# A change to a kernel

A Trainium2 kernel in Tile. Each change is traced through the code before it is run; then its result is given, and at the end why.

## The inputs

From the reference program:

~~~python
D_MODEL = 1024
BATCH = 1
SEQ = 1024
DEPTH = 1
GRID_W = 64
CTX_LEN = 256
EPS = 1e-6
GLA_HEADS = 4
GLA_DK = D_MODEL // (2 * GLA_HEADS)
GLA_DV = D_MODEL // GLA_HEADS
GLA_WIDTH = GLA_HEADS * GLA_DV
GLA_RANK = 16
GLA_TAU = 16.0
GLA_CHUNK = 64
DIFF_DK = 64
DIFF_DV = 2 * DIFF_DK
DIFF_HEADS = D_MODEL // DIFF_DV
DIFF_WIDTH = DIFF_HEADS * DIFF_DV
Q_BLOCK = 128
ROPE_BASE = 10000.0
ROPE_AXIS_DIM = DIFF_DK // 2
IN_SIZES = (GLA_HEADS * GLA_DK, GLA_HEADS * GLA_DK, GLA_WIDTH, GLA_WIDTH, 2 * GLA_RANK,
            DIFF_HEADS * 2 * DIFF_DK, DIFF_HEADS * 2 * DIFF_DK, DIFF_WIDTH, DIFF_WIDTH,
            D_MODEL, D_MODEL)
IN_WIDTH = sum(IN_SIZES)
kernel_name = 'hybrid_gla_diffattn_gated_parallel_block'
_drawn_inputs = setup_inputs
def setup_inputs(seed: int = 0) -> dict:
    key = jax.random.key(seed)
    ks = jax.random.split(key, 17)
    nrm = lambda k, shape, s: jax.random.normal(k, shape, jnp.float32) * s
    return {
        'x': nrm(ks[0], (BATCH, SEQ, D_MODEL), 1.0),
        'c': nrm(ks[1], (BATCH, D_MODEL), 1.0),
        'ctx': nrm(ks[2], (BATCH, CTX_LEN, D_MODEL), 1.0),
        'c_ctx': nrm(ks[3], (D_MODEL,), 1.0),
        'w_ada': nrm(ks[4], (DEPTH, D_MODEL, 3 * D_MODEL), D_MODEL ** -0.5),
        'b_ada': nrm(ks[5], (DEPTH, 3 * D_MODEL), 0.02),
        'w_in': nrm(ks[6], (DEPTH, D_MODEL, IN_WIDTH), D_MODEL ** -0.5),
        'gla_w_decay': nrm(ks[7], (DEPTH, 2, GLA_RANK, GLA_HEADS * GLA_DK), GLA_RANK ** -0.5),
        'gla_b_decay': nrm(ks[8], (DEPTH, 2, GLA_HEADS * GLA_DK), 0.1),
        'gla_norm': 1.0 + nrm(ks[9], (DEPTH, GLA_DV), 0.02),
        'diff_q_norm': 1.0 + nrm(ks[10], (DEPTH, DIFF_DK), 0.02),
        'diff_k_norm': 1.0 + nrm(ks[11], (DEPTH, DIFF_DK), 0.02),
        'diff_lambda': nrm(ks[12], (DEPTH, 4, DIFF_DK), 0.1),
        'diff_norm': 1.0 + nrm(ks[13], (DEPTH, DIFF_DV), 0.02),
        'w_br_gla': nrm(ks[14], (DEPTH, GLA_WIDTH, D_MODEL), GLA_WIDTH ** -0.5),
        'w_br_diff': nrm(ks[15], (DEPTH, DIFF_WIDTH, D_MODEL), DIFF_WIDTH ** -0.5),
        'w_out': nrm(ks[16], (DEPTH, D_MODEL, D_MODEL), D_MODEL ** -0.5),
    }
def setup_inputs(seed=0):
    import zlib
    import numpy as np
    out = dict(_drawn_inputs(seed))
    spreads = {}
    factors = {'ctx': 2.682,
     'gla_b_decay': 4.365,
     'gla_norm': 8.0,
     'diff_q_norm': 8.0,
     'diff_k_norm': 8.0,
     'diff_lambda': 8.0,
     'diff_norm': 8.0}
    for name, (base, spread) in spreads.items():
        noise = np.random.default_rng([zlib.crc32(name.encode()), seed]).standard_normal(out[name].shape)
        drawn = base * np.exp(spread * noise) if base else spread * noise
        out[name] = __import__('jax').numpy.asarray(drawn.astype(out[name].dtype))
    for name, factor in factors.items():
        out[name] = (out[name] * factor).astype(out[name].dtype)
    return out
~~~

## The kernel

This version passes the check below. Parts that the changes do not touch are left out, as marked.

~~~python
import numpy as np
import concourse.bass as bass
import concourse.tile as tile
from concourse import mybir
from concourse.masks import make_identity
F32 = mybir.dt.float32
BF16 = mybir.dt.bfloat16
F32R = mybir.dt.float32r
AF = mybir.ActivationFunctionType
ALU = mybir.AluOpType
AX = mybir.AxisListType
PSUM = bass.MemoryType.PSUM
DRAM = bass.MemoryType.DRAM
P = 128
D = 1024
S = 1024
CTX = 256
T = S + CTX
NK = D // P
EPS = 1e-6
C_GQ, C_GK, C_GV, C_GG, C_LR = 0, 512, 1024, 2048, 3072
C_DQ, C_DK, C_DV, C_DG, C_MG, C_MD = 3104, 4128, 5152, 6176, 7200, 8224
class Hybrid:
    def __init__(self, tc, nc, a, out):
        self.tc, self.nc, self.a, self.out = tc, nc, a, out
# ... lines 26 to 34 stand in the diff
    def dram(self, name, shape, dt=F32):
        return self.dp.tile(shape, dt, tag=name, name=name)
    def dma(self, dst, src):
        if dst.dtype != F32:
            dst = dst.bitcast(F32)
        if src.dtype != F32:
            src = src.bitcast(F32)
        self.nc.sync.dma_start(dst, src)
    def split_from_psum(self, src, hi, lo):
# ... lines 44 to 53 stand in the diff
            tc.tile_pool(name="cst", bufs=1) as self.cp,
            tc.tile_pool(name="sb", bufs=1) as self.sb,
# ... lines 56 to 72 stand in the diff
        self.d_q = [d(f"d_q{h}", [P, S]) for h in range(4)]
        self.d_k = [d(f"d_k{h}", [P, T]) for h in range(4)]
        self.d_la = [[d(f"d_la{r}{h}", [P, T]) for h in range(4)] for r in range(2)]
        self.d_v = [d(f"d_v{h}", [T, 256]) for h in range(4)]
        self.d_gg = [d(f"d_gg{h}", [S, 256]) for h in range(4)]
        self.d_aT = [[d(f"d_aT{j}{i}", [P, S]) for i in range(8)] for j in range(2)]
        self.d_bT = [[d(f"d_bT{j}{i}", [P, S]) for i in range(8)] for j in range(2)]
        self.d_qT = [[d(f"d_qT{j}{i}", [P, S]) for i in range(8)] for j in range(2)]
        self.d_kT = [[d(f"d_kT{j}{i}", [P, T]) for i in range(8)] for j in range(2)]
        self.d_dv = [[d(f"d_dv{j}{i}", [T, P]) for i in range(8)] for j in range(2)]
        self.d_dg = [d(f"d_dg{i}", [S, P]) for i in range(8)]
        self.d_m = [[d(f"d_m{j}{i}", [P, S]) for i in range(8)] for j in range(2)]
    def consts(self):
        nc, a = self.nc, self.a
        self.ident = self.c("ident", [P, P])
# ... lines 88 to 94 stand in the diff
        self.dma(self.rows[0:8], a["c"].rearrange("o (r p) -> (o r) p", p=P))
        self.dma(self.rows[8:16], a["c_ctx"].rearrange("(r p) -> r p", p=P))
        self.dma(self.rows[16:24], a["gla_b_decay"][0].rearrange("e (r p) -> (e r) p", p=P))
        self.dma(self.rows[24:40], a["b_ada"][0, 0:2048].rearrange("(r p) -> r p", p=P))
        th = self.c("th", [16, P])
        nc.scalar.activation(th, self.rows[0:16], AF.Tanh, scale=0.5)
        nc.vector.tensor_scalar(th, th, 1.0, 0.5, ALU.add, ALU.mult)
        nc.vector.tensor_tensor(self.rows[0:16], self.rows[0:16], th, ALU.mult)
        pt = self.ps("tp", [P, 40])
        nc.tensor.transpose(pt, self.rows, self.ident[:40, :40])
        self.col = self.c("col", [P, 40])
        nc.vector.tensor_copy(self.col, pt)
# ... lines 107 to 113 stand in the diff
            xt = self.t("g5", [P, D])
            src = a["x"][0, i * P:(i + 1) * P] if i < 8 else a["ctx"][0, (i - 8) * P:(i - 7) * P]
            self.dma(xt, src)
# ... lines 117 to 135 stand in the diff
            ctx = half == 2
            n = 256 if ctx else 512
            idx = [8, 9] if ctx else [4 * half + j for j in range(4)]
            pt = self.ps("tp", [P, 512])
            for j, i in enumerate(idx):
                nc.tensor.transpose(pt[:, j * P:(j + 1) * P], xs[i][:, k * P:(k + 1) * P], self.ident)
            s = 1 if ctx else 0
            v = self.t("k1" if ctx else "w", [P, n])
            nc.scalar.activation(v, pt[:, :n], AF.Identity, bias=self.shsc[:, k, s:s + 1],
                                 scale=self.shsc[:, 8 + k, s:s + 1])
            hi = self.t("k1" if ctx else "h", [P, n], F32R)
            lo = self.t("k1" if ctx else "h", [P, n], F32R)
            nc.gpsimd.tensor_scalar(hi, v, 1.0, 0.0, ALU.mult, ALU.add)
            nc.vector.tensor_tensor(lo, v, hi.bitcast(F32), ALU.subtract)
            if ctx:
# ... lines 151 to 165 stand in the diff
            xload(i)
            xnorm(i)
        for k in range(NK):
            hblock(k, 2)
        for i in order[6:]:
            xload(i)
            xnorm(i)
        for k in range(NK):
            hblock(k, 1)
    def tables(self):
        nc, a = self.nc, self.a
        def bc(ap, n):
            return ap.unsqueeze(0).to_broadcast([P, n])
        g = self.c("gains", [P, 2, 2, 64])
        for i, nm in enumerate(("diff_q_norm", "diff_k_norm")):
            self.dma(g[:, i, 0], bc(a[nm][0], 64))
            gr = g[:, i, 1].rearrange("p (x h e) -> p x h e", h=2, e=16)
# ... lines 183 to 194 stand in the diff
            self.rope.append(tb)
        self.ggla = self.c("ggla", [P, 256])
        self.dma(self.ggla, bc(a["gla_norm"][0], 256))
        nc.gpsimd.tensor_scalar(self.ggla, self.ggla, 0.5, 0.0, ALU.mult, ALU.add)
        self.gdif = self.c("gdif", [P, P])
        self.dma(self.gdif, bc(a["diff_norm"][0], P))
        nc.gpsimd.tensor_scalar(self.gdif, self.gdif, 1.0 - self.LAM_INIT, 0.5, ALU.mult, ALU.mult)
        lp = self.c("lp", [P, 4, 64])
        self.dma(lp, a["diff_lambda"][0].unsqueeze(0).to_broadcast([P, 4, 64]))
        lm = self.c("lm", [P, 2, 64])
        nc.vector.tensor_tensor(lm, lp[:, 0::2], lp[:, 1::2], ALU.mult)
        ls = self.c("ls", [P, 2])
        nc.vector.tensor_reduce(ls, lm, AX.X, ALU.add)
        nc.scalar.activation(ls, ls, AF.Exp)
        self.nlam = self.c("nlam", [P, 1])
# ... lines 210 to 224 stand in the diff
                ls.append(lo)
        return hs, ls
    def mm3(self, out, sh, sl, mh, ml, first, last):
        nc = self.nc
        nc.tensor.matmul(out, sh, mh, start=first, stop=False)
        nc.tensor.matmul(out, sh, ml, start=False, stop=False)
        nc.tensor.matmul(out, sl, mh, start=False, stop=last)
# ... lines 232 to 235 left out
    def hm(self, j, k, half):
        return self.hc[j][k] if half == 2 else self.hx[j][k][half]
    def job_nat(self, w, tiles, post):
        wh, wl = w
        for i in tiles:
            pm = self.ps("mm", [P, 512])
            for k in range(NK):
                self.mm3(pm, self.hs(0, k, i), self.hs(1, k, i), wh[k], wl[k], k == 0, k == NK - 1)
            post(i, pm)
            yield
    def job_tr(self, w, halves, post):
        wh, wl = w
        for s in range(4):
            for half in halves:
                n = 256 if half == 2 else 512
                pm = self.ps("mm", [P, 512])
                for k in range(NK):
                    self.mm3(pm[:, :n], wh[k][:, s * P:(s + 1) * P], wl[k][:, s * P:(s + 1) * P],
                             self.hm(0, k, half), self.hm(1, k, half), k == 0, k == NK - 1)
                post(s, half, pm[:, :n])
                yield
# ... lines 257 to 260 left out
    def hspan(half):
        return (0, 256) if half == 2 else (CTX + half * 512, 512)
    def phase_a(self):
        self.win = self.a["w_in"][0]
        self.job_lr()
        allt = list(range(8)) + [8, 9]
# ... lines 267 to 303 stand in the diff
            pass
    def job_lr(self):
        nc, a = self.nc, self.a
        raw = self.t("p", [P, NK, 32])
        self.dma(raw, self.win[:, C_LR:C_LR + 32].rearrange("(k p) c -> p k c", p=P))
        wh = self.t("g5", [P, NK, 96], F32R)
        wl = self.t("g5", [P, NK, 96], F32R)
        for r in range(3):
            nc.scalar.activation(wh[:, :, r * 32:(r + 1) * 32], raw, AF.Copy)
# ... lines 313 to 321 left out
        dws = self.t("g5", [96, 1024], F32R)
        nc.scalar.activation(dws, dw, AF.Copy)
        nc.vector.tensor_tensor(dws[64:96], dw[64:96], dws[64:96].bitcast(F32), ALU.subtract)
        lrs = self.t("g5", [96, T], F32R)
        for half in range(3):
            o, n = self.hspan(half)
            pm = self.ps("mm", [P, 512])
            for k in range(NK):
                self.mm3(pm[:96, :n], wh[:, k, :], wl[:, k, :], self.hm(0, k, half), self.hm(1, k, half),
                         k == 0, k == NK - 1)
# ... lines 332 to 337 stand in the diff
                for h in (2 * hh, 2 * hh + 1):
                    bcol = self.col[:, 16 + e * 4 + h:17 + e * 4 + h]
                    et = self.t("g5", [P, T])
# ... lines 341 to 347 stand in the diff
                        nc.vector.tensor_scalar(mt[:, o:o + n], pm[:, :n], bcol, 0.0, ALU.add, ALU.min)
                    nc.vector.scalar_tensor_tensor(et, mt, 2.0, et, ALU.mult, ALU.subtract)
# ... lines 350 to 359 stand in the diff
        self.nc.scalar.activation(st, pm, AF.Copy)
        self.dma(self.d_k[s][:, o:o + n], st)
    def post_gq(self, s, half, pm):
        st = self.t("p", [P, 512])
        self.nc.scalar.activation(st, pm, AF.Copy, scale=float(P) ** -0.5)
        self.dma(self.d_q[s][:, half * 512:(half + 1) * 512], st)
    def post_gv(self, c, i, pm):
        st = self.t("p", [P, 512])
        self.nc.scalar.activation(st, pm, AF.Copy)
        o = self.tok(i)
        for j in range(2):
            self.dma(self.d_v[2 * c + j][o:o + P], st[:, j * 256:(j + 1) * 256])
    def post_dv(self, c, i, pm):
        hi = self.t("p", [P, 512], F32R)
        lo = self.t("p", [P, 512], F32R)
        self.split_from_psum(pm, hi, lo)
        o = self.tok(i)
        for j in range(4):
            self.dma(self.d_dv[0][4 * c + j][o:o + P], hi[:, j * P:(j + 1) * P])
# ... lines 379 to 408 stand in the diff
            nc.tensor.transpose(pt[:, j * P:(j + 1) * P], rf[:, j * P:(j + 1) * P], self.ident)
        hi = self.t("p", [P, 512], F32R)
        lo = self.t("p", [P, 512], F32R)
        self.split_from_psum(pt, hi, lo)
        dst = self.d_kT if isk else self.d_qT
        o = self.tok(i) if isk else i * P
        for j in range(4):
            self.dma(dst[0][4 * c + j][:, o:o + P], hi[:, j * P:(j + 1) * P])
            self.dma(dst[1][4 * c + j][:, o:o + P], lo[:, j * P:(j + 1) * P])
    def post_gate(self, dif, c, i, pm):
        nc = self.nc
        th = self.t("p", [P, 512])
        nc.scalar.activation(th, pm, AF.Tanh, scale=0.5)
        nc.vector.scalar_tensor_tensor(th, th, 1.0, pm, ALU.add, ALU.mult)
        w = P if dif else 256
        g = self.gdif if dif else self.ggla
        n = 512 // w
        tv = th.rearrange("p (n w) -> p n w", w=w)
        nc.gpsimd.tensor_tensor(tv, tv, g.unsqueeze(1).to_broadcast([P, n, w]), ALU.mult)
        dst = self.d_dg if dif else self.d_gg
        for j in range(n):
            self.dma(dst[n * c + j][i * P:(i + 1) * P], tv[:, j])
    def post_m(self, dif, c, s, half, pm):
        st = self.t("p", [P, 512])
        self.nc.scalar.activation(st, pm, AF.Tanh, scale=0.5)
        self.dma(self.d_m[dif][4 * c + s][:, half * 512:(half + 1) * 512], st)
    def gla_head(self, h):
# ... lines 436 to 445 left out
        tb = self.t("sm", [P, 10, 1])
# ... lines 447 to 453 left out
        cf = cf2.rearrange("p (c t) -> p c t", t=P)
# ... lines 455 to 461 left out
        def kstate(g, arg):
# ... lines 463 to 465 left out
            pt = self.ps("gt", [P, 2, P])
            for j in range(2):
                nc.tensor.transpose(pt[:, j], e[:, j], self.ident)
            kt = self.t("k1", [P, 2, P])
# ... lines 470 to 472 left out
            pu = self.ps("gt", [P, 256])
# ... lines 474 to 479 left out
        sb = {}
        st = None
        for g in (0, 4, 3, 2, 1):
            v = vload(g)
            kt = kstate(g, eb[:, 2 * g:2 * g + 2])
            for j in (1, 0):
# ... lines 486 to 490 left out
                st = upd(st, kt, v, j, db[:, c:c + 1], self.t("k1", [P, 256]))
            yield
        stf = None
        for g in range(5):
# ... lines 495 to 547 left out
            for j in range(2):
                c = 2 * g + j
                psc = self.ps("gs", [P, 2, 2, 64])
# ... lines 551 to 554 left out
                sc = self.t("k1", [P, 2, P])
# ... lines 556 to 561 left out
                po = self.ps("go", [P, 256])
# ... lines 563 to 567 left out
                gt = self.t("k1", [P, 256])
                r0 = (c - 2) * P
                self.dma(gt, self.d_gg[h][r0:r0 + P])
                sq = self.t("k1", [P, 256])
                ss = self.t("sm", [P, 1])
                nc.scalar.activation(sq, po, AF.Square, accum_out=ss)
                nc.gpsimd.tensor_scalar(ss, ss, 1.0 / 256, EPS, ALU.mult, ALU.add)
                nc.gpsimd.tensor_tensor(ss, ss, self.nhalf[:, 0:1], ALU.pow)
                nc.vector.scalar_tensor_tensor(sq, po, ss, gt, ALU.mult, ALU.mult)
                pt = self.ps("tp", [P, 2, P])
                for x in range(2):
                    nc.tensor.transpose(pt[:, x], sq[:, x * P:(x + 1) * P], self.ident)
                hi = self.t("k1", [P, 2, P], F32R)
                lo = self.t("k1", [P, 2, P], F32R)
                self.split_from_psum(pt, hi, lo)
                for x in range(2):
# ... lines 584 to 648 stand in the diff
        aT = []
        for kp in range(5):
            pt = self.ps("b1", [P, 2, 256])
            for b in range(2):
# ... lines 653 to 660 stand in the diff
    def att_av(self, r, aT):
        nc = self.nc
        po = self.ps("b1", [P, 256])
        for kt in range(10):
# ... lines 665 to 671 stand in the diff
        nc = self.nc
# ... lines 673 to 679 stand in the diff
            nc.scalar.activation(oo[:, x], pt[:, x], AF.Square, accum_out=ss[:, x:x + 1])
            nc.gpsimd.tensor_tensor(z2[:, x:x + 1], zs[x][:, 0:1], zs[x][:, 0:1], ALU.mult)
        nc.gpsimd.tensor_scalar(ss, ss, 1.0 / P, 0.0, ALU.mult, ALU.add)
        nc.gpsimd.tensor_scalar(z2, z2, EPS, 0.0, ALU.mult, ALU.add)
# ... lines 684 to 713 stand in the diff
        self.att_fin(r, hd, pr, ot, [a0[1], a1[1]])
    def phase_c(self):
# ... lines 716 to 725 stand in the diff
                                  .rearrange("(k p) c -> p k c", p=P))
                for j in range(2):
                    k = 2 * kk + j
                    nc.tensor.matmul(pm, cb[:, k], raw[:, j], start=(k == 0), stop=(k == 7))
            gs = gb[:, c * 512:(c + 1) * 512]
            nc.vector.tensor_tensor(gs, pm, gs, ALU.add)
            nc.gpsimd.tensor_scalar(gs, gs, 0.5, 0.0, ALU.mult, ALU.add)
        wbr = (a["w_br_gla"][0], a["w_br_diff"][0])
        wout = a["w_out"][0]
        steps = []
        for half in range(2):
            for c in range(2):
                for j in range(2):
                    steps.append(("br", half, c, j))
            for c in range(2):
# ... lines 741 to 747 stand in the diff
            for i in range(8):
                pr = []
                for x in range(2):
                    tt = self.t("h", [P, 512], F32R)
                    self.dma(tt, src[j][x][i][:, half * 512:(half + 1) * 512])
                    pr.append(tt)
                r.append(pr)
# ... lines 755 to 759 left out
        y = {}
        for n, (kind, half, c, j) in enumerate(steps):
            nxt = None
            for s in range(4):
                if s == 1 and n + 1 < len(steps):
# ... lines 765 to 803 stand in the diff
            if kind == "br" and half == 0 and c == 1:
                act[j, 1] = ldact(j, 1)
            w = nxt
_INS = ["x", "c", "ctx", "c_ctx", "w_ada", "b_ada", "w_in", "gla_w_decay", "gla_b_decay", "gla_norm",
# ... lines 808 to 816 left out
def kernel(**inputs):
    import concourse.bacc as bacc
    from concourse.bass_utils import run_bass_kernel_spmd
    nc = bacc.Bacc("TRN2", target_bir_lowering=False, num_devices=1)
    arrays, aps = {}, {}
    for name in _INS + ["rope"]:
        arr = _rope_tables() if name == "rope" else np.ascontiguousarray(inputs[name])
# ... lines 824 to 830 stand in the diff
~~~

## The check

Each version is built for the chip and then run in the instruction-level simulator with its race detector on. The run must end, and the outputs must be finite and agree with the reference within bounds. A version can fail by a data race, a semaphore race, a deadlock, NaN or inf, wrong values, a read of memory that it has not written, or a refusal by the build. The simulator fills memory that was never written with NaN and refuses most reads of bytes that still belong to an earlier tile. Tile gives a tile its slot at its first write; tiles of one tag take their slots in the order in which the code first writes them, while other ready work may be reordered; a deadlock over slots is found when the kernel is built. The race detector takes semaphore waits and drains, with what follows from them, as order. Queue order serves between TensorE's matmuls and transposes, except in the row-tile case below; on another engine it does not order a compute instruction's write after an earlier compute instruction's read, whatever the distance. It also counts as data races, when nothing orders them, two engines on one PSUM bank and 32-partition quadrant, reads included; two matmuls from different row tiles of one tiling mode into one bank and quadrant; and two Pool instructions in which different Q7 cores both read or both write the same 16 partitions, the cores being counted from each operand's start partition. A wait on an engine's compute instruction covers its earlier compute instructions. Most reads of SBUF or PSUM bytes last written under another tensor's name are refused, padding included.

## Change 1, to the kernel above

~~~diff
--- before.py
+++ after.py
@@ -26,9 +26,9 @@
         self.n = 0
     def t(self, tag, shape, dt=F32):
         self.n += 1
-        return self.sb.tile(shape, dt, tag=tag, name=f"{tag}_{self.n}", bufs=self.BUFS[tag])
-    def c(self, name, shape, dt=F32):
-        return self.cp.tile(shape, dt, tag=name, name=name)
+        return getattr(self, self.HOME[tag]).tile(shape, dt, tag=tag, name=f"{tag}_{self.n}", bufs=self.BUFS[tag])
+    def c(self, name, shape, dt=F32, pool=None):
+        return (pool or self.cp).tile(shape, dt, tag=name, name=name)
     def ps(self, tag, shape, dt=F32):
         self.n += 1
         return self.pp.tile(shape, dt, tag=tag, name=f"{tag}_{self.n}", bufs=self.PBUFS[tag])
@@ -44,10 +44,22 @@
         nc = self.nc
         nc.scalar.activation(hi, src, AF.Copy)
         nc.vector.tensor_tensor(lo, src, hi.bitcast(F32), ALU.subtract)
-    BUFS = dict(h=32, k1=24, w=20, raw=3, p=8, g5=6, sm=24)
-    PBUFS_A = dict(mm=3, tp=2, gs=1, go=1, gt=1)
-    PBUFS_B = dict(s3=2, b1=2)
-    PBUFS_C = dict(mm=6)
+    BUFS = dict(
+        h=32, raw=3, sm=24,
+        w=20, p=8, k1=24, g5=6,
+        kqv=22, wt=4, e5=5, at=12, b1k=8,
+        y=5, yy=16, wc=24, o=8,
+    )
+    PBUFS = dict(mm=3, tp=2, gs=1, go=1, gt=1, s5=1, b1=2, mb=1, mc=6)
+    HOME = {}
+    for _t in ("h", "raw", "sm"):
+        HOME[_t] = "sb"
+    for _t in ("w", "p", "k1", "g5"):
+        HOME[_t] = "sbA"
+    for _t in ("kqv", "wt", "e5", "at", "b1k"):
+        HOME[_t] = "sbB"
+    for _t in ("y", "yy", "wc", "o"):
+        HOME[_t] = "sbC"
     def build(self):
         tc = self.tc
         with (
@@ -56,17 +68,23 @@
             tc.tile_pool(name="dr", bufs=1, space=DRAM) as self.dp,
         ):
             self.scratch()
-            with tc.tile_pool(name="psA", bufs=1, space=PSUM) as self.pp:
-                self.PBUFS = self.PBUFS_A
+            with (
+                tc.tile_pool(name="sbA", bufs=1) as self.sbA,
+                tc.tile_pool(name="psA", bufs=1, space=PSUM) as self.pp,
+            ):
                 self.consts()
                 self.prologue()
                 self.tables()
                 self.phase_a()
-            with tc.tile_pool(name="psB", bufs=1, space=PSUM) as self.pp:
-                self.PBUFS = self.PBUFS_B
+            with (
+                tc.tile_pool(name="sbB", bufs=1, reuse_waits="tile") as self.sbB,
+                tc.tile_pool(name="psB", bufs=1, space=PSUM, reuse_waits="tile") as self.pp,
+            ):
                 self.phase_b()
-            with tc.tile_pool(name="psC", bufs=1, space=PSUM) as self.pp:
-                self.PBUFS = self.PBUFS_C
+            with (
+                tc.tile_pool(name="sbC", bufs=1, reuse_waits="tile") as self.sbC,
+                tc.tile_pool(name="psC", bufs=1, space=PSUM, reuse_waits="tile") as self.pp,
+            ):
                 self.phase_c()
     def scratch(self):
         d = self.dram
@@ -88,7 +106,7 @@
         make_identity(nc, self.ident)
         self.nhalf = self.c("nhalf", [P, 8])
         nc.gpsimd.memset(self.nhalf, -0.5)
-        self.mask = self.c("mask", [P, T], BF16)
+        self.mask = self.c("mask", [P, T], BF16, self.sbA)
         nc.gpsimd.memset(self.mask, 1.0)
         nc.gpsimd.memset(self.mask[:, 0:T:P], 0.0)
         self.rows = self.c("rows", [40, P])
@@ -107,7 +125,6 @@
     def prologue(self):
         nc, a = self.nc, self.a
         wada = a["w_ada"][0]
-        pa = self.ps("gs", [P, 16, 2])
         xs = [None] * 10
         order = [0, 1, 2, 3, 8, 9, 4, 5, 6, 7]
         def xload(i):
@@ -117,19 +134,34 @@
             xs[i] = xt
         def xnorm(i):
             xt = xs[i]
-            sq = self.t("raw", [P, D])
+            sq = self.t("p", [P, D], BF16)
             ss = self.t("sm", [P, 1])
             nc.scalar.activation(sq, xt, AF.Square, accum_out=ss)
             nc.gpsimd.tensor_scalar(ss, ss, 1.0 / D, EPS, ALU.mult, ALU.add)
             nc.gpsimd.tensor_tensor(ss, ss, self.nhalf[:, 0:1], ALU.pow)
             nc.vector.tensor_scalar(xt, xt, ss, None, ALU.mult)
+        pa = [self.ps(tg, [2, 512]) for tg in ("mm", "mm", "gs", "go")]
+        for k in range(NK):
+            if k % 2 == 0:
+                xload(order[k // 2])
+            wt = [self.t("w", [P, 2, 256]) for _ in range(4)]
+            for m in range(4):
+                self.dma(wt[m], wada[k * P:(k + 1) * P, m * 512:(m + 1) * 512].rearrange("p (a b) -> p a b", a=2))
+            for m in range(4):
+                nc.tensor.matmul(pa[m], self.col[:, k:k + 9:8], wt[m].rearrange("p a b -> p (a b)"),
+                                 start=(k == 0), stop=(k == NK - 1))
+        for i in order[:4]:
+            xnorm(i)
         self.shsc = self.c("shsc", [P, 16, 2])
-        def ada(m):
-            wt = self.t("raw", [P, NK, P])
-            self.dma(wt, wada[:, m * P:(m + 1) * P].rearrange("(k p) c -> p k c", p=P))
-            for k in range(NK):
-                nc.tensor.matmul(pa[:, m, :], wt[:, k, :], self.col[:, k:k + 9:8],
-                                 start=(k == 0), stop=(k == NK - 1))
+        pt = self.ps("gt", [P, 16, 2])
+        for m in range(4):
+            md = self.t("p", [2, 512])
+            nc.scalar.activation(md, pa[m], AF.Copy)
+            for x in range(4):
+                nc.tensor.transpose(pt[:, 4 * m + x], md[:, x * P:(x + 1) * P], self.ident[:2, :2])
+        bb = self.col[:, 24:40].unsqueeze(2).to_broadcast([P, 16, 2])
+        nc.vector.tensor_tensor(self.shsc, pt, bb, ALU.add)
+        nc.vector.tensor_scalar(self.shsc[:, 8:16], self.shsc[:, 8:16], 1.0, None, ALU.add)
         self.hx = [[[None] * 2 for _ in range(NK)] for _ in range(2)]
         self.hc = [[None] * NK for _ in range(2)]
         def hblock(k, half):
@@ -151,15 +183,6 @@
                 self.hc[0][k], self.hc[1][k] = hi, lo
             else:
                 self.hx[0][k][half], self.hx[1][k][half] = hi, lo
-        for i in order[:4]:
-            xload(i)
-            xnorm(i)
-        for m in range(16):
-            ada(m // 2 + 8 * (m % 2))
-        b = self.col[:, 24:40]
-        bb = b.unsqueeze(2).to_broadcast([P, 16, 2])
-        nc.vector.tensor_tensor(self.shsc, pa, bb, ALU.add)
-        nc.vector.tensor_scalar(self.shsc[:, 8:16], self.shsc[:, 8:16], 1.0, None, ALU.add)
         for k in range(NK):
             hblock(k, 0)
         for i in order[4:6]:
@@ -183,12 +206,13 @@
             sr = a[nm][0].rearrange("(x h e) -> x h e", h=2, e=16)
             for hh in range(2):
                 self.dma(gr[:, :, hh, :], sr[:, 1 - hh, :].unsqueeze(0).to_broadcast([P, 2, 16]))
+        nc.vector.tensor_scalar(g[:, 0], g[:, 0], 0.125, None, ALU.mult)
         self.gains = g
         self.rope = []
         cs = self.t("g5", [P, 2, 8, 64])
         self.dma(cs, a["rope"].rearrange("c (i p) e -> p c i e", p=P))
         for i in range(2):
-            tb = self.c(f"rope{i}", [P, 2, 8, 64])
+            tb = self.c(f"rope{i}", [P, 2, 8, 64], F32, self.sbA)
             for j in range(2):
                 nc.gpsimd.tensor_tensor(tb[:, j], cs[:, j],
                                         g[:, i, j].unsqueeze(1).to_broadcast([P, 8, 64]), ALU.mult)
@@ -210,15 +234,15 @@
         nc.vector.tensor_tensor(self.nlam, ls[:, 1:2], ls[:, 0:1], ALU.subtract)
         nc.vector.tensor_scalar(self.nlam, self.nlam, self.LAM_INIT, None, ALU.subtract)
     LAM_INIT = 0.8 - 0.6 * float(np.exp(-0.3 * 0))
-    def wload(self, src, c0, n=512):
+    def wload(self, src, c0, tag="w", n=512):
         nc = self.nc
         hs, ls = [], []
         for kk in range(NK // 2):
             raw = self.t("raw", [P, 2, n])
             self.dma(raw, src[kk * 256:(kk + 1) * 256, c0:c0 + n].rearrange("(k p) c -> p k c", p=P))
             for j in range(2):
-                hi = self.t("w", [P, n], F32R)
-                lo = self.t("w", [P, n], F32R)
+                hi = self.t(tag, [P, n], F32R)
+                lo = self.t(tag, [P, n], F32R)
                 nc.scalar.activation(hi, raw[:, j], AF.Copy)
                 nc.vector.tensor_tensor(lo, raw[:, j], hi.bitcast(F32), ALU.subtract)
                 hs.append(hi)
@@ -267,37 +291,36 @@
         jobs = []
         def add(c0, mk):
             jobs.append((c0, mk))
-        add(C_GK, lambda w: self.job_tr(w, [0, 1, 2], self.post_gk))
-        for c in range(2):
-            add(C_GV + c * 512, lambda w, c=c: self.job_nat(w, allt, lambda i, pm: self.post_gv(c, i, pm)))
-        for c in range(2):
-            add(C_DK + c * 512, lambda w, c=c: self.job_nat(w, allt, lambda i, pm: self.post_qk(1, c, i, pm)))
-        for c in range(2):
-            add(C_DV + c * 512, lambda w, c=c: self.job_nat(w, allt, lambda i, pm: self.post_dv(c, i, pm)))
-        n_pre = len(jobs) + 3
+        def nat(c0, tiles, post):
+            for c in range(2):
+                yield c0 + c * 512, lambda w, c=c: self.job_nat(w, tiles, lambda i, pm: post(c, i, pm))
         x8 = list(range(8))
-        add(C_GQ, lambda w: self.job_tr(w, [0, 1], self.post_gq))
-        for c in range(2):
-            add(C_GG + c * 512, lambda w, c=c: self.job_nat(w, x8, lambda i, pm: self.post_gate(0, c, i, pm)))
-        for c in range(2):
-            add(C_DQ + c * 512, lambda w, c=c: self.job_nat(w, x8, lambda i, pm: self.post_qk(0, c, i, pm)))
-        for c in range(2):
-            add(C_DG + c * 512, lambda w, c=c: self.job_nat(w, x8, lambda i, pm: self.post_gate(1, c, i, pm)))
-        for c in range(2):
-            add(C_MG + c * 512, lambda w, c=c: self.job_tr(w, [0, 1], lambda s, h, pm: self.post_m(0, c, s, h, pm)))
-        for c in range(2):
-            add(C_MD + c * 512, lambda w, c=c: self.job_tr(w, [0, 1], lambda s, h, pm: self.post_m(1, c, s, h, pm)))
+        dk = list(nat(C_DK, allt, lambda c, i, pm: self.post_qk(1, c, i, pm)))
+        dv = list(nat(C_DV, allt, self.post_dv))
+        gv = list(nat(C_GV, allt, self.post_gv))
+        gg = list(nat(C_GG, x8, lambda c, i, pm: self.post_gate(0, c, i, pm)))
+        dq = list(nat(C_DQ, x8, lambda c, i, pm: self.post_qk(0, c, i, pm)))
+        dg = list(nat(C_DG, x8, lambda c, i, pm: self.post_gate(1, c, i, pm)))
+        gk = (C_GK, lambda w: self.job_tr(w, [0, 2, 1], self.post_gk))
+        gq = (C_GQ, lambda w: self.job_tr(w, [0, 1], self.post_gq))
+        jobs = [gk, dk[0], dv[0], dk[1], dv[1], gv[0], gv[1], gq, gg[0], gg[1], dq[0], dg[0], dq[1], dg[1]]
+        n_gla = 9
         def gla_all():
             for h in range(4):
                 yield from self.gla_head(h)
         gla = gla_all()
+        la = self.job_la()
         w = self.wload(self.win, jobs[0][0])
+        self.job_lr()
         for n, (c0, mk) in enumerate(jobs):
             nxt = None
             for step, _ in enumerate(mk(w)):
                 if step == 2 and n + 1 < len(jobs):
                     nxt = self.wload(self.win, jobs[n + 1][0])
-                if n >= n_pre:
+                if n < 2:
+                    next(la, None)
+                if n >= n_gla:
+                    next(gla, None)
                     next(gla, None)
             w = nxt
         for _ in gla:
@@ -332,6 +355,10 @@
             dst = lrs[:, o:o + n]
             nc.scalar.activation(dst, pm[:96, :n], AF.Copy)
             nc.vector.tensor_tensor(dst[32:64], pm[32:64, :n], dst[32:64].bitcast(F32), ALU.subtract)
+        self.lr = (dws, lrs)
+    def job_la(self):
+        nc = self.nc
+        dws, lrs = self.lr
         for e in range(2):
             for hh in range(2):
                 ex, mn = [], []
@@ -341,7 +368,7 @@
                     mt = self.t("g5", [P, T])
                     for half in range(3):
                         o, n = self.hspan(half)
-                        pm = self.ps("mm", [P, 512])
+                        pm = self.ps(("gs", "go", "gt")[half], [P, 512])
                         nc.tensor.matmul(pm[:, :n], dws[:, (e * 4 + h) * P:(e * 4 + h + 1) * P], lrs[:, o:o + n],
                                          start=True, stop=True)
                         nc.scalar.activation(et[:, o:o + n], pm[:, :n], AF.Identity, bias=bcol)
@@ -350,10 +377,12 @@
                     nc.scalar.activation(et, et, AF.Exp)
                     ex.append(et)
                     mn.append(mt)
+                    yield
                 for j in range(2):
                     nc.scalar.activation(ex[j], ex[j], AF.Ln, bias=1.0)
                     nc.vector.tensor_tensor(mn[j], mn[j], ex[j], ALU.subtract)
                     self.dma(self.d_la[e][2 * hh + j], mn[j])
+                yield
     def post_gk(self, s, half, pm):
         o, n = self.hspan(half)
         st = self.t("p", [P, n])
@@ -379,30 +408,29 @@
             self.dma(self.d_dv[1][4 * c + j][o:o + P], lo[:, j * P:(j + 1) * P])
     def post_qk(self, isk, c, i, pm):
         nc = self.nc
-        sq = self.t("p", [P, 512])
-        nc.scalar.activation(sq, pm, AF.Square)
+        g8 = lambda ap: ap.unsqueeze(1).to_broadcast([P, 8, 64])
+        pv = pm.rearrange("p (g e) -> p g e", e=64)
+        sq = self.t("p", [P, 8, 64])
+        nc.scalar.activation(sq, pv, AF.Square)
         ss = self.t("sm", [P, 8])
-        nc.vector.tensor_reduce(ss, sq.rearrange("p (g e) -> p g e", e=64), AX.X, ALU.add)
+        nc.vector.tensor_reduce(ss, sq, AX.X, ALU.add)
         nc.gpsimd.tensor_scalar(ss, ss, 1.0 / 64, EPS, ALU.mult, ALU.add)
         nc.gpsimd.tensor_tensor(ss, ss, self.nhalf, ALU.pow)
-        xn = self.t("p", [P, 8, 64])
-        nc.vector.tensor_tensor(xn, pm.rearrange("p (g e) -> p g e", e=64), ss.unsqueeze(2).to_broadcast([P, 8, 64]),
-                                ALU.mult)
+        r = self.t("p", [P, 8, 64])
         if i >= 8:
-            r = self.t("p", [P, 8, 64])
-            nc.gpsimd.tensor_tensor(r, xn, self.gains[:, isk, 0].unsqueeze(1).to_broadcast([P, 8, 64]), ALU.mult)
+            nc.vector.tensor_tensor(r, pv, g8(self.gains[:, isk, 0]), ALU.mult)
         else:
             cs, sn = self.rope[isk][:, 0, i], self.rope[isk][:, 1, i]
-            r = self.t("p", [P, 8, 64])
-            nc.gpsimd.tensor_tensor(r, xn, cs.unsqueeze(1).to_broadcast([P, 8, 64]), ALU.mult)
-            r2 = sq.rearrange("p (g a h e) -> p g a h e", a=2, h=2, e=16)
-            xv = xn.rearrange("p g (a h e) -> p g a h e", a=2, h=2, e=16)
-            sv = sn.rearrange("p (a h e) -> p a h e", a=2, h=2, e=16)
-            for a in range(2):
-                for hh in range(2):
-                    nc.gpsimd.tensor_tensor(r2[:, :, a, hh, :], xv[:, :, a, 1 - hh, :],
-                                            sv[:, a, hh, :].unsqueeze(1).to_broadcast([P, 8, 16]), ALU.mult)
-            nc.vector.tensor_tensor(r, r, sq.rearrange("p (g e) -> p g e", e=64), ALU.add)
+            nc.vector.tensor_tensor(r, pv, g8(cs), ALU.mult)
+            r2 = self.t("p", [P, 8, 64])
+            rv = r2.rearrange("p g (a h e) -> p g a h e", a=2, h=2)
+            xv = pv.rearrange("p g (a h e) -> p g a h e", a=2, h=2)
+            sv = sn.rearrange("p (a h e) -> p a h e", a=2, h=2)
+            for hh in range(2):
+                nc.vector.tensor_tensor(rv[:, :, :, hh], xv[:, :, :, 1 - hh],
+                                        sv[:, :, hh].unsqueeze(1).to_broadcast([P, 8, 2, 16]), ALU.mult)
+            nc.vector.tensor_tensor(r, r, r2, ALU.add)
+        nc.gpsimd.tensor_tensor(r, r, ss.unsqueeze(2).to_broadcast([P, 8, 64]), ALU.mult)
         pt = self.ps("tp", [P, 512])
         rf = r.rearrange("p g e -> p (g e)")
         for j in range(4):
@@ -584,65 +612,57 @@
                     self.dma(self.d_aT[0][2 * h + x][:, r0:r0 + P], hi[:, x])
                     self.dma(self.d_aT[1][2 * h + x][:, r0:r0 + P], lo[:, x])
                 yield
-    SPANS = ((0, 512), (512, 512), (1024, 256))
+    SPANS = (((0, 512), (512, 512), (1024, 256)), ((0, 256), (256, 512), (768, 512)))
     def att_load(self, hd):
-        nc = self.nc
-        r = dict(K=[[], []], Q=[[], []], QL=[], VH=[], VL=[])
+        r = dict(K=[[], []], Q=[[], []], QL=[[], []], VH=[], VL=[])
         for comp in range(2):
             rows = slice(64 * comp, 64 * comp + 64)
-            hip = slice(0, 64) if comp == 0 else slice(64, 128)
-            lop = slice(64, 128) if comp == 0 else slice(0, 64)
-            for o, n in self.SPANS:
-                kt = self.t("w", [P, n], F32R)
-                self.dma(kt[hip], self.d_kT[0][hd][rows, o:o + n])
-                self.dma(kt[lop], self.d_kT[1][hd][rows, o:o + n])
+            for o, n in self.SPANS[comp]:
+                kt = self.t("kqv", [P, n], F32R)
+                self.dma(kt[0:64], self.d_kT[0][hd][rows, o:o + n])
+                self.dma(kt[64:128], self.d_kT[1][hd][rows, o:o + n])
                 r["K"][comp].append(kt)
-        for half in range(2):
-            cs = slice(half * 512, half * 512 + 512)
-            for comp in range(2):
-                rows = slice(64 * comp, 64 * comp + 64)
-                qt = self.t("w", [P, 512], F32R)
-                for b in range(2):
-                    self.dma(qt[64 * b:64 * b + 64], self.d_qT[0][hd][rows, cs])
-                r["Q"][comp].append(qt)
-            ql = self.t("w", [P, 512], F32R)
-            self.dma(ql, self.d_qT[1][hd][:, cs])
-            r["QL"].append(ql)
+        self.att_loadq(r, hd, 0)
         for j, nm in enumerate(("VH", "VL")):
             for b, n in ((0, 4), (4, 4), (8, 2)):
-                vt = self.t("h", [P, n, P], F32R)
+                vt = self.t("kqv", [P, n, P], F32R)
                 self.dma(vt, self.d_dv[j][hd][b * P:(b + n) * P].rearrange("(c p) e -> p c e", p=P))
                 r[nm].append(vt)
-        r["G"] = self.t("raw", [P, 8, P])
-        self.dma(r["G"], self.d_dg[hd].rearrange("(c p) e -> p c e", p=P))
         return r
+    def att_loadq(self, r, hd, half):
+        cs = slice(half * 512, half * 512 + 512)
+        for comp in range(2):
+            rows = slice(64 * comp, 64 * comp + 64)
+            for j, nm in enumerate(("Q", "QL")):
+                qt = self.t("kqv", [P, 512], F32R)
+                for b in range(2):
+                    self.dma(qt[64 * b:64 * b + 64], self.d_qT[j][hd][rows, cs])
+                r[nm][comp].append(qt)
     def att_scores(self, r, qt):
         nc = self.nc
         half, qo = qt // 4, (qt % 4) * P
-        E, Z = [], []
         mx = self.t("sm", [P, 2])
         zz = self.t("sm", [P, 2])
+        sc = self.ps("s5", [P, 2 * T])
         for comp in range(2):
-            rows = slice(64 * comp, 64 * comp + 64)
-            sc = self.ps("s3", [P, T])
-            for x, (o, n) in enumerate(self.SPANS):
+            for x, (o, n) in enumerate(self.SPANS[comp]):
                 kt = r["K"][comp][x]
-                nc.tensor.matmul(sc[:, o:o + n], r["Q"][comp][half][:, qo:qo + P], kt, start=True, stop=False)
-                nc.tensor.matmul(sc[:, o:o + n], r["QL"][half][rows, qo:qo + P], kt[rows], start=False, stop=True)
-            nc.vector.tensor_reduce(mx[:, comp:comp + 1], sc, AX.X, ALU.max)
-            nc.gpsimd.tensor_scalar(mx[:, comp:comp + 1], mx[:, comp:comp + 1], -0.125, 0.0, ALU.mult, ALU.add)
-            e = self.t("g5", [P, T])
-            nc.scalar.activation(e, sc, AF.Exp, bias=mx[:, comp:comp + 1], scale=0.125,
+                po = sc[:, comp * T + o:comp * T + o + n]
+                nc.tensor.matmul(po, r["Q"][comp][half][:, qo:qo + P], kt, start=True, stop=False)
+                nc.tensor.matmul(po, r["QL"][comp][half][:, qo:qo + P], kt, start=False, stop=True)
+        E = []
+        for comp in range(2):
+            sv = sc[:, comp * T:(comp + 1) * T]
+            nc.vector.tensor_reduce(mx[:, comp:comp + 1], sv, AX.X, ALU.max, negate=True)
+            e = self.t("e5", [P, T])
+            nc.scalar.activation(e, sv, AF.Exp, bias=mx[:, comp:comp + 1],
                                  accum_out=zz[:, comp:comp + 1])
             E.append(e)
         cf = self.t("sm", [P, 1])
         nc.vector.reciprocal(cf, zz[:, 1:2])
         nc.vector.tensor_scalar(cf, cf, zz[:, 0:1], self.nlam, ALU.mult, ALU.mult)
-        if qt % 2 == 0 or True:
-            nc.gpsimd.tensor_scalar(E[1], E[1], cf, 0.0, ALU.mult, ALU.add)
-            nc.gpsimd.tensor_tensor(E[0], E[0], E[1], ALU.add)
-        else:
-            nc.vector.scalar_tensor_tensor(E[0], E[1], cf, E[0], ALU.mult, ALU.add)
+        nc.gpsimd.tensor_scalar(E[1], E[1], cf, 0.0, ALU.mult, ALU.add)
+        nc.gpsimd.tensor_tensor(E[0], E[0], E[1], ALU.add)
         return E[0], zz
     def att_trans(self, es):
         nc = self.nc
@@ -653,8 +673,8 @@
                 for x in range(2):
                     kt = 2 * kp + b
                     nc.tensor.transpose(pt[:, b, x * P:(x + 1) * P], es[x][:, kt * P:(kt + 1) * P], self.ident)
-            hi = self.t("h", [P, 2, 256], F32R)
-            lo = self.t("h", [P, 2, 256], F32R)
+            hi = self.t("at", [P, 2, 256], F32R)
+            lo = self.t("at", [P, 2, 256], F32R)
             self.split_from_psum(pt, hi, lo)
             aT.append((hi, lo))
         return aT
@@ -665,7 +685,7 @@
             vh, vl = r["VH"][kt // 4][:, kt % 4], r["VL"][kt // 4][:, kt % 4]
             ah, al = aT[kt // 2][0][:, kt % 2], aT[kt // 2][1][:, kt % 2]
             self.mm3(po, vh, vl, ah, al, kt == 0, kt == 9)
-        ot = self.t("k1", [P, 256])
+        ot = self.t("b1k", [P, 256])
         nc.scalar.activation(ot, po, AF.Copy)
         return ot
     def att_fin(self, r, hd, pr, ot, zs):
@@ -673,7 +693,9 @@
         pt = self.ps("b1", [P, 2, P])
         for x in range(2):
             nc.tensor.transpose(pt[:, x], ot[:, x * P:(x + 1) * P], self.ident)
-        oo = self.t("k1", [P, 2, P])
+        oo = self.t("b1k", [P, 2, P])
+        g = self.t("b1k", [P, 2, P])
+        self.dma(g, self.d_dg[hd][pr * 256:(pr + 1) * 256].rearrange("(c p) e -> p c e", p=P))
         ss = self.t("sm", [P, 2])
         z2 = self.t("sm", [P, 2])
         for x in range(2):
@@ -684,30 +706,55 @@
         nc.gpsimd.tensor_tensor(ss, ss, z2, ALU.add)
         nc.gpsimd.tensor_tensor(ss, ss, self.nhalf[:, 0:2], ALU.pow)
         for x in range(2):
-            nc.vector.scalar_tensor_tensor(oo[:, x], pt[:, x], ss[:, x:x + 1], r["G"][:, 2 * pr + x], ALU.mult, ALU.mult)
+            nc.vector.scalar_tensor_tensor(oo[:, x], pt[:, x], ss[:, x:x + 1], g[:, x], ALU.mult, ALU.mult)
         pb = self.ps("b1", [P, 2, P])
         for x in range(2):
             nc.tensor.transpose(pb[:, x], oo[:, x], self.ident)
-        hi = self.t("k1", [P, 2, P], F32R)
-        lo = self.t("k1", [P, 2, P], F32R)
+        hi = self.t("b1k", [P, 2, P], F32R)
+        lo = self.t("b1k", [P, 2, P], F32R)
         self.split_from_psum(pb, hi, lo)
         for j, b in enumerate((hi, lo)):
             self.dma(self.d_bT[j][hd][:, pr * 256:(pr + 1) * 256], b.rearrange("p x t -> p (x t)"))
+    def fill(self):
+        nc = self.nc
+        for dif, c0 in ((0, C_MG), (1, C_MD)):
+            for s in range(8):
+                raw = self.t("raw", [P, NK, P])
+                o = c0 + s * P
+                self.dma(raw, self.win[:, o:o + P].rearrange("(k p) c -> p k c", p=P))
+                hi = self.t("wt", [P, NK, P], F32R)
+                lo = self.t("wt", [P, NK, P], F32R)
+                nc.scalar.activation(hi, raw, AF.Copy)
+                nc.vector.tensor_tensor(lo, raw, hi.bitcast(F32), ALU.subtract)
+                for half in range(2):
+                    pm = self.ps("mb", [P, 512])
+                    for k in range(NK):
+                        self.mm3(pm, hi[:, k], lo[:, k], self.hm(0, k, half), self.hm(1, k, half), k == 0, k == NK - 1)
+                    st = self.t("at", [P, 512])
+                    nc.scalar.activation(st, pm, AF.Tanh, scale=0.5)
+                    self.dma(self.d_m[dif][s][:, half * 512:(half + 1) * 512], st)
+                    yield
     def phase_b(self):
         pend = None
-        r = None
+        fill = self.fill()
         nxt = self.att_load(0)
+        next(fill)
         for hd in range(8):
             r = nxt
             for pr in range(4):
-                if pr == 1 and hd < 7:
+                if pr == 1:
+                    self.att_loadq(r, hd, 1)
+                if pr == 2 and hd < 7:
                     nxt = self.att_load(hd + 1)
                 a0 = self.att_scores(r, 2 * pr)
-                a1 = self.att_scores(r, 2 * pr + 1)
                 if pend:
                     self.att_tail(*pend)
+                a1 = self.att_scores(r, 2 * pr + 1)
+                next(fill, None)
                 pend = (r, hd, pr, a0, a1)
         self.att_tail(*pend)
+        for _ in fill:
+            pass
     def att_tail(self, r, hd, pr, a0, a1):
         aT = self.att_trans([a0[0], a1[0]])
         ot = self.att_av(r, aT)
@@ -716,10 +763,10 @@
         nc, a = self.nc, self.a
         cb = self.t("raw", [P, NK, P])
         nc.vector.tensor_copy(cb, self.col[:, 0:8].unsqueeze(2).to_broadcast([P, NK, P]))
-        gb = self.t("g5", [P, D])
+        gb = self.c("gb", [P, D], F32, self.sbC)
         self.dma(gb, a["b_ada"][0, 2048:3072].unsqueeze(0).to_broadcast([P, D]))
         for c in range(2):
-            pm = self.ps("mm", [P, 512])
+            pm = self.ps("mc", [P, 512])
             for kk in range(4):
                 raw = self.t("raw", [P, 2, 512])
                 self.dma(raw, a["w_ada"][0, kk * 256:(kk + 1) * 256, 2048 + c * 512:2560 + c * 512]
@@ -741,7 +788,7 @@
                 steps.append(("out", half, c, 0))
         def ldw(s):
             kind, half, c, j = s
-            return self.wload(wbr[j] if kind == "br" else wout, c * 512)
+            return self.wload(wbr[j] if kind == "br" else wout, c * 512, "wc")
         src = (self.d_aT, self.d_bT)
         def ldact(j, half):
             r = []
@@ -765,39 +812,33 @@
                     nxt = ldw(steps[n + 1])
                 if kind == "br":
                     dt = 4 * c + s
-                    mt = self.t("p", [P, 512])
+                    mt = self.t("o", [P, 512])
                     self.dma(mt, self.d_m[j][dt][:, half * 512:(half + 1) * 512])
-                    pm = self.ps("mm", [P, 512])
+                    pm = self.ps("mc", [P, 512])
                     for k in range(NK):
                         ah, al = act[j, half][k]
                         self.mm3(pm, w[0][k][:, s * P:(s + 1) * P], w[1][k][:, s * P:(s + 1) * P], ah, al,
                                  k == 0, k == NK - 1)
                     if j == 0:
-                        y[dt] = self.t("p", [P, 512])
+                        y[dt] = self.t("y", [P, 512])
                         nc.vector.scalar_tensor_tensor(y[dt], mt, 1.0, pm, ALU.add, ALU.mult)
                     else:
                         nc.vector.scalar_tensor_tensor(mt, mt, 1.0, pm, ALU.add, ALU.mult)
                         nc.vector.tensor_tensor(mt, mt, y[dt], ALU.add)
-                        if dt < 5:
-                            yy = self.t("g5", [P, 2, 512], F32R)
-                            parts = [(yy[:, 0], yy[:, 1])]
-                        else:
-                            parts = [(self.t("k1", [P, 256], F32R), self.t("k1", [P, 256], F32R)) for _ in range(2)]
-                        n_ = 512 // len(parts)
-                        for x, (hi, lo) in enumerate(parts):
-                            sx = mt[:, x * n_:(x + 1) * n_]
-                            nc.scalar.activation(hi, sx, AF.Copy)
-                            nc.vector.tensor_tensor(lo, sx, hi.bitcast(F32), ALU.subtract)
-                        y[dt] = [(hi[:, o:o + P], lo[:, o:o + P]) for hi, lo in parts for o in range(0, n_, P)]
+                        hi = self.t("yy", [P, 512], F32R)
+                        lo = self.t("yy", [P, 512], F32R)
+                        nc.scalar.activation(hi, mt, AF.Copy)
+                        nc.vector.tensor_tensor(lo, mt, hi.bitcast(F32), ALU.subtract)
+                        y[dt] = (hi, lo)
                 else:
                     row = half * 512 + s * P
-                    xt = self.t("p", [P, 512])
+                    xt = self.t("o", [P, 512])
                     self.dma(xt, a["x"][0, row:row + P, c * 512:(c + 1) * 512])
-                    pm = self.ps("mm", [P, 512])
+                    pm = self.ps("mc", [P, 512])
                     for k in range(NK):
-                        self.mm3(pm, y[k][s][0], y[k][s][1], w[0][k], w[1][k],
+                        self.mm3(pm, y[k][0][:, s * P:(s + 1) * P], y[k][1][:, s * P:(s + 1) * P], w[0][k], w[1][k],
                                  k == 0, k == NK - 1)
-                    ot = self.t("p", [P, 512])
+                    ot = self.t("o", [P, 512])
                     nc.vector.tensor_tensor(ot, pm, gb[:, c * 512:(c + 1) * 512], ALU.mult)
                     nc.vector.tensor_tensor(ot, ot, xt, ALU.add)
                     self.dma(self.out[0, row:row + P, c * 512:(c + 1) * 512], ot)
@@ -824,7 +865,7 @@
         arrays[f"in_{name}"] = arr
         aps[name] = nc.dram_tensor(f"in_{name}", arr.shape, mybir.dt.from_np(arr.dtype), kind="ExternalInput").ap()
     out = nc.dram_tensor("out_dram", (1, S, D), F32, kind="ExternalOutput").ap()
-    with tile.TileContext(nc) as tc:
+    with tile.TileContext(nc, schedule_with_timeline_sim=True) as tc:
         Hybrid(tc, nc, aps, out).build()
     r = run_bass_kernel_spmd(nc, [arrays], core_ids=[0])
     return r.results[0]["out_dram"]
~~~

### Trace

1. The hunks, in order.
- `t`/`c`: `t` routes tags to pools through `HOME`, `c` takes an optional pool.
- `BUFS`/`PBUFS`: new tags kqv, wt, e5, at, b1k, y, yy, wc, o; PSUM tags s5=1, b1=2, mb=1, mc=6.
- `build`: sbA, sbB, sbC scoped per phase, the B and C pools with `reuse_waits="tile"`.
- `mask` and the rope tables move to sbA.
- prologue: `sq` becomes a BF16 "p" tile; adaLN matmuls write four `[2,512]` PSUM tiles, transposed into "gt".
- tables: q gains times 0.125.
- `wload` takes a tag.
- phase_a: new job order, second `job_lr()` call, `job_la` as generator, m-jobs removed.
- `post_qk`: rope before the norm factor, read from PSUM on VectorE.
- attention: kqv loads, one `[P,2*T]` score tile, `negate=True`, gate loaded in `att_fin`.
- `fill`: m-projections in phase B; phase_b reordered.
- phase_c: tags mc, wc, o, y, yy.
- `schedule_with_timeline_sim=True`.

2. PSUM space. A: 3+2+1+1+1 = 8 banks; `pa` holds mm, mm, gs, go and `pt` holds gt. B: s5 is 2560×4 = 10240 B = 5 banks, +2 +1 = 8. C: 6. Each fits the 8 banks.

3. SBUF, KiB per partition. sb: h 32×2 = 64, raw 3×4 = 12, sm about 1: 77. sbA: w 40, p 16, k1 24, g5 30, mask 2.5, rope 8: 120.5. sbB: kqv 44, wt 16, e5 25, at 24, b1k 8: 117. sbC: y 10, yy 32, wc 48, o 16, gb 4: 110. cst is about 6. The peak near 203.5 is within 5 KiB of 208, so in bytes: 65536+12288+768+40960+16384+24576+30720+2560+8192 = 201984. The printed constants add 512+32+512+512+160+128+1024+1024+512+1024+512+64 = 6016, total 208000 against about 212,800. The tile sizes in `gla_head` are left out; the printed ones fit.

4. Prologue. k=0,2,4,6 load `xs` 0..3 into four g5 slots. `pa[m]` each have a bank, `start=(k == 0)`. The result `[2,512]` has row s = c or c_ctx; `pt[:, 4*m+x]` receives columns m·512+x·128, index 4m+x = old m. All 16 slices are written before the add with `bb`. The "w" tiles `wt` are read within their k trip and freed. Layout matches the old `pa[:, m, :]`.

5. g5 slots around the two `job_lr()` calls (6 slots). `phase_a` keeps `self.job_lr()` at its top and the diff adds another after `wload`. First call: wh, wl, dw, dws, lrs; nothing reads this dws or this lrs after the subtract, so they are released. The second call rewrites `self.lr`; `job_la` is a generator whose body first runs at `next(la)`, so it takes the second pair. Live then: dws, lrs, et, mt, et, mt = 6. The next pair needs slots freed by the Ln and DMA written before it. Lines 313 to 321 are left out. The duplicate costs time only.

6. Is `la` drained? It yields 3 per (e,hh), 12 in all. Job 0 has 4×3 = 12 steps, so the last `d_la` DMA is issued before yield 12, ahead of GLA at n=9. GLA needs gk (0), gv (5,6), gq (7), gg. Job 8 is gg[0], job 9 is gg[1], which writes `d_gg[2]`, `d_gg[3]`. During job 9, 8 steps give 16 `next(gla)`. Head 0 yields 5 in the backward loop and at least about 8 in the output loop, so 16 yields reach head 1 at most, which reads `d_gg[1]` from job 8. Heads 2 and 3 come after job 9.

7. `post_qk`. rstd is constant per 64-group, so rope then scale equals scale then rope. Each VectorE op has at most one PSUM input; the GpSimd multiply touches SBUF only. The 0.125 is applied to `g[:, 0]`, both rows, before the rope tables are formed; queries use tiles 0..7 only, so the scale reaches all scores. p tiles per call: sq, r, r2, hi, lo = 5 of 8.

8. Score banks. comp 0 spans: 0-512, 512-1024, 1024-1280. comp 1 at +1280: 1280-1536, 1536-2048, 2048-2560. No matmul crosses a bank. Bank 2 holds two groups. Does the second `start=True` spoil the first? The Trainium skill, "PSUM — Partial Sum Buffer", states that the flag clears bits, not data; comp 0's group ends at its `stop=True` before comp 1 starts, so its sums stay. Both matmuls use 128 rows, no row tiles. Product: [qh;qh]·[kh;kl] + [ql;ql]·[kh;kl] is the full split product. ScalarE Exp on comp 0 and VectorE max on comp 1 share bank 2 within one tile, which Tile's bank tracker serializes. `negate=True` yields −max as the bias with scale 1; its implementation is not printed.

9. kqv slots, 22. `att_load`: 6 K, 4 Q/QL, 6 V = 16; `att_loadq` 4 more. Head 0: 16, then 20 at pr=1. At pr=2 the next 16 begin. Q half 0 (4 tiles) is last read at qt=3, so 6 slots are available: the six K tiles land, and live = K6+V6+Qh1 4+K' 6 = 22. The Q' tiles need head 0's K or Qh1 freed, after scores of qt=7, which are written later in the code.

10. Does that later work need a kqv slot or anything behind the blocked DMAs? Scores qt 4..7 need s5, e5, sm. e5 at pr=2: live E0 of the pending pair (2), a0 writes 2, E1 freed; `att_tail` frees the pair; a1 writes 2. Peak 4 of 5. `att_tail` needs at (10 of 12, `st` one more), b1k (ot, oo, g, hi, lo = 5 of 8) and the DMA of `g` on the sync queue. That DMA is of another tag, and other ready work may be reordered past tiles without a slot. After qt=7 ten slots free: Q' 4 and V' 6 make 22 with old V 6 and K' 6. Head 1 pr=0 runs scores, the tail of head 0 frees old V, then `att_loadq` at pr=1 takes 4. No cycle; the same count holds to hd=7, which loads nothing further.

11. `fill`. 32 yields; 1 + 32 calls drain it. `d_m[dif][s]`, s=0..7, matches the old `4*c+s`. `hm` with half 0,1 reads "h" tiles in sb, still open; attention no longer takes "h". wt: hi, lo of 4 KiB, 4 slots. `self.win` persists. Phase C's `ldact` takes h slots after the last fill matmul.

12. Phase C. y: four live after j=0, each freed at j=1; the next c finds them free. yy: 16 for half 0, read by both out steps, freed before half 1's j=1 writes. wc: 16 live plus 8 of the next; the rest wait for s=3 of the current step, which needs only o, mc and yy. `raw`: `cb` holds one of 3 until the gate matmuls end. `gb` is written by DMA before its first read.

13. No certain fault was found. The tightest points are the kqv count of exactly 22 and the shared bank 2 of `sc`; the latter is closed by `start=False, stop=True` ending comp 0 before comp 1's first matmul. Remaining risks, in order: a slot deadlock at build, an SBUF refusal, a race at pool reuse. The forecast is a pass.

Verdict before the run: it passes the check (chance of passing: 62 in 100).

### Result

The version passed the check.

## Why change 1 passed

A near version failed with a data race:

~~~text
PsumBankConflict: PSUM bank conflict (core 0): PE WRITE(s5_1822_8991) and the earlier PE WRITE(s5_1822_8991) both use PSUM bank 3, partitions 0-31, and nothing orders them: the earlier instruction is PE instruction #4005 and engine PE is only synchronized with PE instructions through #3977. PSUM collision: two Tensor Engine matmuls from different row tiles (stationary operands at SBUF partitions 0 and 64, tiling mode 64x128) write the same PSUM bank quadrant (partitions 0-127 and 0-127) without ordering. The PE array runs different row tiles of one tiling mode concurrently; on trn2 this is NRT error 1004 (PSUM_COLLISION) at 4 or more fp32 columns per matmul and silently wrong sums at 1-2 col [cut]
~~~

From that version to this one (the hunks that bear on the fault; 4 others are left out):

~~~diff
--- before.py
+++ after.py
@@ -614,13 +615,11 @@
     SPANS = (((0, 512), (512, 512), (1024, 256)), ((0, 256), (256, 512), (768, 512)))
     def att_load(self, hd):
-        r = dict(K=[[], []], Q=[[], []], QL=[], VH=[], VL=[])
+        r = dict(K=[[], []], Q=[[], []], QL=[[], []], VH=[], VL=[])
         for comp in range(2):
             rows = slice(64 * comp, 64 * comp + 64)
-            hip = slice(0, 64) if comp == 0 else slice(64, 128)
-            lop = slice(64, 128) if comp == 0 else slice(0, 64)
             for o, n in self.SPANS[comp]:
                 kt = self.t("kqv", [P, n], F32R)
-                self.dma(kt[hip], self.d_kT[0][hd][rows, o:o + n])
-                self.dma(kt[lop], self.d_kT[1][hd][rows, o:o + n])
+                self.dma(kt[0:64], self.d_kT[0][hd][rows, o:o + n])
+                self.dma(kt[64:128], self.d_kT[1][hd][rows, o:o + n])
                 r["K"][comp].append(kt)
         self.att_loadq(r, hd, 0)
@@ -635,11 +634,9 @@
         for comp in range(2):
             rows = slice(64 * comp, 64 * comp + 64)
-            qt = self.t("kqv", [P, 512], F32R)
-            for b in range(2):
-                self.dma(qt[64 * b:64 * b + 64], self.d_qT[0][hd][rows, cs])
-            r["Q"][comp].append(qt)
-        ql = self.t("kqv", [P, 512], F32R)
-        self.dma(ql, self.d_qT[1][hd][:, cs])
-        r["QL"].append(ql)
+            for j, nm in enumerate(("Q", "QL")):
+                qt = self.t("kqv", [P, 512], F32R)
+                for b in range(2):
+                    self.dma(qt[64 * b:64 * b + 64], self.d_qT[j][hd][rows, cs])
+                r[nm][comp].append(qt)
     def att_scores(self, r, qt):
         nc = self.nc
@@ -649,17 +646,15 @@
         sc = self.ps("s5", [P, 2 * T])
         for comp in range(2):
-            rows = slice(64 * comp, 64 * comp + 64)
             for x, (o, n) in enumerate(self.SPANS[comp]):
                 kt = r["K"][comp][x]
                 po = sc[:, comp * T + o:comp * T + o + n]
                 nc.tensor.matmul(po, r["Q"][comp][half][:, qo:qo + P], kt, start=True, stop=False)
-                nc.tensor.matmul(po, r["QL"][half][rows, qo:qo + P], kt[rows], start=False, stop=True)
+                nc.tensor.matmul(po, r["QL"][comp][half][:, qo:qo + P], kt, start=False, stop=True)
         E = []
         for comp in range(2):
             sv = sc[:, comp * T:(comp + 1) * T]
-            nc.vector.tensor_reduce(mx[:, comp:comp + 1], sv, AX.X, ALU.max)
-            nc.gpsimd.tensor_scalar(mx[:, comp:comp + 1], mx[:, comp:comp + 1], -0.125, 0.0, ALU.mult, ALU.add)
+            nc.vector.tensor_reduce(mx[:, comp:comp + 1], sv, AX.X, ALU.max, negate=True)
             e = self.t("e5", [P, T])
-            nc.scalar.activation(e, sv, AF.Exp, bias=mx[:, comp:comp + 1], scale=0.125,
+            nc.scalar.activation(e, sv, AF.Exp, bias=mx[:, comp:comp + 1],
                                  accum_out=zz[:, comp:comp + 1])
             E.append(e)
~~~

The most fragile place is `sc = self.ps("s5", [P, 2 * T])`. It puts both components in one five-bank tile: comp 0's span at columns 1024-1280 and comp 1's span at 1280-1536 share the tile's third bank.

The near version had the same tile, but its second matmul was `r["QL"][half][rows, qo:qo + P], kt[rows]`. That is a 64-row matmul, from partition 0 for comp 0 and from partition 64 for comp 1. The message names this pair: stationary operands at partitions 0 and 64, tiling mode 64x128, one bank. Both writes in the message are to the s5 tile, and its third bank is the only one both components write, so that is the message's bank 3.

The rule is in the message and in the Trainium skill, "PSUM — Partial Sum Buffer": different row tiles may not write one bank at the same time, and software must order them.

The kernel before the change had those 64-row matmuls too. There `sc = self.ps("s3", [P, T])` was taken per comp, so the two row tiles wrote different tiles.

Here `att_loadq` copies QL into both partition halves, and `r["QL"][comp][half][:, qo:qo + P], kt` uses all 128 rows. No row tiles remain, and the check takes queue order between TensorE instructions as order. The pass is a simulator result; the chip was not run.

The trace in hindsight. Step 8 decided it: "Both matmuls use 128 rows, no row tiles". Step 13 is false where it calls bank 2 closed by `start=False, stop=True`: ending comp 0's group before comp 1 starts settles the written-bits, not the collision. The near version had the same flags in the same order and failed.

Step 9 stands: its kqv sum recounts to 22. Step 3's 768 B for sm is too low, since `self.t("sm", [P, 10, 1])` is 40 B and 24 slots take at least 960 B; the total still fits. Step 12's "needs only o, mc and yy" omits the "y" tile that the j == 0 steps take; four of its five slots suffice.

Steps 3, 5 and 6 rested on left-out lines; the "about 8" yields were a guess. Step 8 took `negate=True` on trust. The pass settles the slot deadlock, the SBUF refusal and the pool-reuse race, for the build and simulator.

To carry over. When two accumulation groups are merged into one multi-bank PSUM tile, list the banks they share and check the start partition and row count of every matmul writing there. Matmuls from different row tiles of one tiling mode must not write one bank and quadrant without an explicit order; separate banks or, as here, 128-row matmuls throughout avoid the pair.
